# A change to a kernel

A Trainium2 kernel in raw Bass. Each change is traced through the code before it is run; then its result is given, and at the end why.

## The inputs

From the reference program:

~~~python
D_MODEL = 1024
BATCH = 1
SEQ = 256
DEPTH = 2
N_MIXERS = 2
N_SSM_LAYERS = (DEPTH + 1) // 2
N_ATTN_LAYERS = DEPTH // 2
SSM_WIDTH = D_MODEL
SSM_GROUP = 16
SSM_GROUPS = SSM_WIDTH // SSM_GROUP
SSM_STATE = 64
DT_MIN = 1e-3
DT_MAX = 1e-1
HEAD_DIM = 128
N_HEADS = D_MODEL // HEAD_DIM
ATTN_WIDTH = N_HEADS * HEAD_DIM
ROT_DIM = HEAD_DIM // 4
ROPE_THETA = 500000.0
MOBA_BLOCK = 256
MOBA_TOPK = 3
Q_CHUNK = 128
NORM_EPS = 1e-6
MLA_HEADS = 8
MLA_NOPE = 64
MLA_ROPE = 32
MLA_V = 64
MLA_Q_RANK = 256
MLA_KV_RANK = 128
Q_BLOCK = 128
CONV_CH = 512
CONV_WIDTH = 31
RET_HEADS = 4
RET_DK = 128
RET_DV = 256
RET_CHUNK = 128
FFN_HIDDEN = -(-8 * D_MODEL // (3 * 256)) * 256
N_BRANCH = 3
ROPE_BASE = 10000.0
EPS = 1e-6
IN_SPLITS = (MLA_Q_RANK, MLA_KV_RANK, MLA_ROPE, 2 * CONV_CH,
             RET_HEADS * RET_DK, RET_HEADS * RET_DK, RET_HEADS * RET_DV, RET_HEADS * RET_DV,
             N_BRANCH * D_MODEL)
_drawn_inputs = setup_inputs
def setup_inputs(seed=0):
    out = dict(first_inputs(seed))
    for name, value in second_inputs(seed + 1).items():
        if name != "x":
            out[name + "_2"] = value
    return out
def setup_inputs(seed=0):
    import zlib
    import numpy as np
    out = dict(_drawn_inputs(seed))
    spreads = {}
    factors = {'norm_g': 3.538,
     'ssm_a_re': 43.493,
     'ssm_b_glu': 8.0,
     'attn_q_gain': 8.0,
     'attn_k_gain': 8.0,
     'ln_ffn_post_2': 16.783,
     'mla_q_norm_2': 21.819,
     'mla_kv_norm_2': 8.0,
     'conv_ln_g_2': 22.512,
     'conv_ln_b_2': 23.856,
     'ret_gn_g_2': 27.552,
     'ln_mix_post_2': 8.0,
     'ln_ffn_pre_2': 3.658,
     'conv_b_dw_2': 8.0,
     'ret_decay_logits_2': 29.72}
    for name, (base, spread) in spreads.items():
        noise = np.random.default_rng([zlib.crc32(name.encode()), seed]).standard_normal(out[name].shape)
        drawn = base * np.exp(spread * noise) if base else spread * noise
        out[name] = __import__('jax').numpy.asarray(drawn.astype(out[name].dtype))
    for name, factor in factors.items():
        out[name] = (out[name] * factor).astype(out[name].dtype)
    return out
~~~

## The kernel

This version passes the check below. Parts that the changes do not touch are left out, as marked.

~~~python
import math
from contextlib import ExitStack
import numpy as np
import concourse.bass as bass
from concourse import mybir
F32 = mybir.dt.float32
F32R = mybir.dt.float32r
I32 = mybir.dt.int32
ALU = mybir.AluOpType
ACT = mybir.ActivationFunctionType
AX = mybir.AxisListType.X
P = 128
SEQ = 256
TT = SEQ // P
D = 1024
DT = D // P
EPS = 1e-6
GROUPS, GROUP, STATE = 64, 16, 64
SUB = 8
NSUB = SEQ // SUB
Q = GROUPS // 2
PARTS = 4
PQ = Q // PARTS
PCOLS = D // PARTS
JB = P // NSUB
GB = GROUPS // PARTS // JB
HEADS, HD = 8, 128
ROT = HD // 4
DEPTH2 = 2
MLA_H, NOPE, ROPE, MV = 8, 64, 32, 64
MQK = NOPE + ROPE
QR, KVR = 256, 128
CONV, TAPS = 512, 31
PAD = TAPS // 2
RH, RDK, RDV = 4, 128, 256
HID = 2816
HT = HID // P
# ... lines 38 to 114 left out
def build(nc, stream, consts, x_in, ssm_ab, ssm_ldt, ssm_bc, rows, qk_gain, positions, decay, conv_p, lat_gain, out):
    table, slots, _ = weight_plan()
    NS = len(slots)
    u_scr = nc.dram_tensor("u_scratch", [SEQ, D], F32, kind="Internal").ap()
    y_scr = nc.dram_tensor("y_scratch", [SEQ, D], F32, kind="Internal").ap()
    ctx = ExitStack()
    with ctx:
        def sb(name, shape, dt=F32, scope=None):
            return (scope or ctx).enter_context(nc.sbuf_tensor(name, shape, dt))
        def sem(name):
            return ctx.enter_context(nc.semaphore(name))
# ... lines 126 to 128 left out
        cst = sb("consts", [P, N_CONST])
# ... lines 130 to 137 stand in the diff
        minus_half = sb("minus_half", [P, 16])
        lg = sb("log_gamma", [P, 16])
        lgw = sb("log_gamma_work", [P, 6, 16])
        rcs = sb("ret_cos_sin", [P, 2, TT, RDK // 2])
# ... lines 142 to 147 stand in the diff
            ab = sb("ssm_ab", [P, 2, Q], F32, s1)
            pdt = sb("ssm_dt", [P, Q], F32, s1)
            par = sb("ssm_par", [P, 20, Q], F32, s1)
# ... lines 151 to 170 stand in the diff
            ev = sb("turn_step", [P, 4, Q], F32, s1)
            yT = hT
        with ExitStack() as s2:
# ... lines 174 to 190 left out
        with ExitStack() as s4:
# ... lines 192 to 204 left out
            gat = sb("gates_T", [P, 3, TT, D], F32, s4)
            with ExitStack() as s5:
                cT = sb("lat_T", [P, TT, QR + KVR + ROPE], F32, s5)
                cnT = sb("lat_norm_T", [P, TT, QR + KVR], F32, s5)
# ... lines 209 to 222 left out
        tp = [ctx.enter_context(nc.psum_tensor(f"turned{i}", [P, 512], F32)) for i in range(2)]
        mx = [ctx.enter_context(nc.psum_tensor(f"mixed{i}", [P, 512], F32)) for i in range(2)]
        consts_in, x_ld, ssm_in = sem("consts_in"), sem("x_in"), sem("ssm_in")
# ... lines 226 to 228 left out
        slot_used = sem("slots_used")
# ... lines 230 to 232 left out
        mixed = sem("mixed_ready")
# ... lines 234 to 236 left out
        rows_normed = sem("rows_normed")
# ... lines 238 to 248 left out
        toeplitz_zero = sem("toeplitz_zero")
        b_mats_made = sem("b_mats_made")
# ... lines 251 to 256 stand in the diff
        u_ordered = sem("u_ordered")
        u_groups_copied = sem("u_groups_copied")
        state_terms_read = sem("state_terms_read")
        states_made = sem("states_made")
        y_copied = sem("y_copied")
        gelu_in = sem("gelu_in")
        gelu_tanh_made = sem("gelu_tanh_made")
        gelu_made = sem("gelu_made")
# ... lines 265 to 267 left out
        glu_rows = sem("glu_rows")
# ... lines 269 to 276 left out
        attn_rows = sem("attn_rows")
# ... lines 278 to 282 left out
        outs_scaled = sem("outs_scaled")
# ... lines 284 to 286 left out
        lat_rows = sem("lat_rows")
# ... lines 288 to 316 left out
        ret_rows = sem("ret_rows")
# ... lines 318 to 321 left out
        merged = sem("merged")
# ... lines 323 to 327 left out
        ffn_tanh = sem("ffn_tanh")
        ffn_rows = sem("ffn_rows")
        decay_in = sem("decay_in")
        ssm_mats_in = sem("ssm_mats_in")
        u_sub_in = sem("u_sub_in")
        toeplitz_in = sem("toeplitz_in")
        y_stored = sem("y_stored")
        y_in = sem("y_in")
        qk_gain_in = sem("qk_gain_in")
        layer_params_in = sem("layer_params_in")
        out_stored = sem("out_stored")
        dve_steps = sem("dve_steps")
        pool_steps = sem("pool_steps")
        u_stored = [sem(f"u_stored{i}") for i in range(2)]
        mix_at, turn_at = {}, {}
# ... lines 343 to 399 left out
        def _(pe):
# ... lines 401 to 403 left out
            def f_tiles(chunk):
                if ".uq." in chunk:
                    return c_hi, c_lo, 0
                if ".ukv." in chunk:
                    return c_hi, c_lo, QR // P
                if ".down." in chunk:
# ... lines 410 to 416 stand in the diff
                    s = slots[pos]
                    c = table[s["chunk"]]
                    par, w = c["index"] % 2, s["width"]
                    hi, lo, k0 = f_tiles(s["chunk"])
                    first, last = pos == c["first"], pos == c["first"] + c["n"] - 1
                    pe.wait_ge(lo_made, pos + 1)
                    for t in range(TT):
                        if first and acc_user[par]:
                            who, value = reader_of(acc_user[par], t)
                            pe.wait_ge(who, value)
                        for kk in range(s["nk"]):
                            k = k0 + s["k"] + kk
                            wh = w_hi[:, pos % R, kk * w:(kk + 1) * w]
                            wl = w_lo[:, pos % R, kk * w:(kk + 1) * w]
                            xh, xl = (f[:, k, t * P:(t + 1) * P] for f in (hi, lo))
                            o = acc[par][t][:, 0:w]
                            pe.matmul(o, xh, wh, start=first and kk == 0, stop=False)
                            pe.matmul(o, xl, wh, start=False, stop=False)
                            i = pe.matmul(o, xh, wl, start=False, stop=last and kk == s["nk"] - 1)
                    i.then_inc(slot_used, 1)
                    acc_user[par] = s["chunk"]
                    pos += 1
            def mix(name, who, value):
                n = len(mix_at)
                mix_at[name] = (n, pos)
                if mix_user[n % 2]:
                    pe.wait_ge(mix_user[n % 2][0], mix_user[n % 2][1])
                mix_user[n % 2] = (who, value)
                return mx[n % 2]
            def turn(name, ktiles, src, ready, feeds=False):
                for k in range(0, ktiles, 2):
                    n = len(turn_at)
                    turn_at[f"{name}.{k // 2}"] = (n, pos)
# ... lines 450 to 456 stand in the diff
                    i.then_inc(turned, 1)
                    if feeds and k >= 4:
                        run(1)
                if feeds:
                    for back in range(min(2, ktiles // 2) - 1, -1, -1):
                        pe.wait_ge(turned_lo, len(turn_at) - back)
                        run(1)
            def split_made():
                pe.wait_ge(turned_lo, len(turn_at))
# ... lines 466 to 473 stand in the diff
                    b = mix(f"ssm{qd}.taps{e}", taps_copied, 2 * qd + e + 1)
                    rowsel = slice(64 * e, 64 * e + 64)
                    for q in range(PQ):
                        o = b[:, q * GROUP:(q + 1) * GROUP]
                        pe.matmul(o, bm[rowsel, 0, q, :], bc[rowsel, 2, :, PQ * qd + q], start=True, stop=False)
                        i = pe.matmul(o, bm[rowsel, 1, q, :], bc[rowsel, 3, :, PQ * qd + q], start=False, stop=True)
                    i.then_inc(mixed, 1)
                for n in range(4):
                    b = mix(f"ssm{qd}.bt{n}", b_T_copied, 4 * qd + n + 1)
                    for k in range(4):
# ... lines 484 to 491 stand in the diff
                    i = pe.transpose(b[:, g * P:(g + 1) * P], uo[:, g, :, :].rearrange("p m c -> p (m c)"), ident)
                i.then_inc(mixed, 1)
                pe.wait_ge(b_T_copied, 4 * (qd + 1))
                pe.wait_ge(u_groups_copied, qd + 1)
                b = mix(f"ssm{qd}.b", state_terms_read, qd + 1)
                for j in range(JB):
                    for g in range(GB):
# ... lines 499 to 516 stand in the diff
                for e in range(2):
                    rowsel = slice(64 * e, 64 * e + 64)
# ... lines 519 to 536 stand in the diff
                    nonlocal spare
# ... lines 538 to 540 left out
                for i in range(n_heads + 1):
# ... lines 542 to 565 left out
                    if i > 0:
# ... lines 567 to 573 left out
                        x.then_inc(mixed, 1)
            pe.wait_ge(attn_qk_roped, 8)
# ... lines 576 to 587 stand in the diff
                for n in range(2):
                    b = mix(f"L{l}.cin{n}", conv_in, 2 * l + n + 1)
# ... lines 590 to 593 left out
                    x.then_inc(mixed, 1)
# ... lines 595 to 608 left out
                for h in range(RH + 1):
                    if h < RH:
# ... lines 611 to 615 left out
                        x.then_inc(mixed, 1)
                    if h > 0:
                        pe.wait_ge(ret_scores, RH * l + h)
                        b = mix(f"L{l}.ro{h - 1}", ret_o_copied, RH * l + h)
                        for n in range(TT):
                            for m in range(TT):
                                x = pe.matmul(b[:, n * RDV:(n + 1) * RDV], r_s[:, (h - 1) % 2, m, n * P:(n + 1) * P],
# ... lines 623 to 629 stand in the diff
                    for k in range(4):
                        x = pe.transpose(b[:, k * P:(k + 1) * P], cacc[:, k, t * P:(t + 1) * P], ident)
                    x.then_inc(mixed, 1)
# ... lines 633 to 635 left out
                for n in range(2):
# ... lines 637 to 640 left out
                            x = pe.transpose(b[:, kk * SEQ + t * P:kk * SEQ + (t + 1) * P], gt[:, t, k * P:(k + 1) * P], ident)
# ... lines 642 to 664 stand in the diff
                sp.dma_start(pdt[64 * e:64 * e + 64, :], ssm_ldt[e, :].partition_broadcast(STATE)).then_inc(ssm_in, 16)
            sp.dma_start(posi[:, :], positions).then_inc(ssm_in, 16)
            sp.dma_start(cst[:, :], consts).then_inc(consts_in, 16)
            for s, d in enumerate(slots):
                n = d["nk"] * d["width"]
                if s >= R:
# ... lines 671 to 676 stand in the diff
        @block.scalar
        def _(act):
            pos = 0
            def make_hi(s):
                n = slots[s]["nk"] * slots[s]["width"]
                act.wait_ge(raw_in[s % R], 16 * (s // R + 1))
                if s >= R:
                    act.wait_ge(slot_used, s - R + 1)
                act.activation(w_hi[:, s % R, 0:n], raw[:, s % R, 0:n], ACT.Copy).then_inc(hi_made, 1)
            splits = splitter(make_hi)
            def take(name):
                n, p = mix_at[name]
                splits(p + R - 1)
                act.wait_ge(mixed, n + 1)
                return mx[n % 2]
            def run(n):
                nonlocal pos
                for name, end in chunks_ending(pos, pos + n):
                    splits(end + R - 1)
                    evac(name)
                pos += n
            def turn_hi(name, dst, ktiles, scale=1.0, k0=0):
                for k in range(0, ktiles, 2):
                    n, p = turn_at[f"{name}.{k // 2}"]
                    splits(p + R - 1)
                    act.wait_ge(turned, n + 1)
                    nk = min(2, ktiles - k)
                    act.activation(dst[:, k0 + k:k0 + k + nk, :], tp[n % 2][:, 0:nk * SEQ].rearrange("p (k t) -> p k t", t=SEQ),
                                   ACT.Copy, scale=scale).then_inc(turned_hi, 1)
# ... lines 706 to 717 left out
            def evac(name):
# ... lines 719 to 730 left out
                for t, b in enumerate(banks_of(act, name)):
# ... lines 732 to 773 left out
                    elif kind == "ffn.":
                        n = HT * l + 2 * i + t
                        if n >= 4:
                            act.wait_ge(ffn_rows, n - 3)
                        act.activation(ft[:, i % 2, t, :], b[:, 0:FCH], ACT.Tanh, scale=0.5).then_inc(ffn_tanh, 1)
            square_sums("hn", x_ld, 16, 0)
            act.wait_ge(ssm_in, 64)
# ... lines 781 to 783 left out
            act.wait_ge(angles, 1)
# ... lines 785 to 792 stand in the diff
                    if qd > 0:
                        act.wait_ge(toeplitz_in, 16 * SUB * qd)
# ... lines 795 to 813 stand in the diff
                        col = (2 * g + e) * GROUP
                        x = act.activation(yk[:, :, col:col + GROUP], b[:, g * P:(g + 1) * P].rearrange("p (l c) -> p l c", c=GROUP), ACT.Copy)
                    x.then_inc(y_copied, 1)
                act.wait_ge(y_copied, 2 * qd + 2)
                for j in range(JB):
                    col = qd * PCOLS + j * GB * GROUP
                    act.dma_start(y_scr[:, col:col + GB * GROUP].rearrange("(k l) d -> k l d", l=SUB),
                                  yk[32 * j:32 * j + 32, :, :]).then_inc(y_stored, 16)
# ... lines 822 to 841 stand in the diff
            turn_hi("yg", f_hi, DT, 0.125)
            run(8)
            square_sums("h1", x_updated, 3)
            turn_hi("h1", f_hi, DT)
            run(16)
            def heads(tag, n_heads, dk, qk, probs, probs_t, stt, base, masked, spare, per_gap):
# ... lines 848 to 852 left out
                for i in range(n_heads + 1):
# ... lines 854 to 861 left out
                    if i < n_heads:
                        b = take(f"{tag}.s{i}")
                        act.wait_ge(max_found, base + i + 1)
                        for t in range(TT):
                            src, col, scale = ((a_s[:, i % 2, t, :], t, 1.0) if masked else
# ... lines 867 to 925 left out
        def _(dve):
# ... lines 927 to 936 left out
            def take(name):
                n, p = mix_at[name]
                splits(p + R - 1)
                dve.wait_ge(mixed, n + 1)
                return mx[n % 2]
            def run(n):
                nonlocal pos
                for name, end in chunks_ending(pos, pos + n):
                    splits(end + R - 1)
                    evac(name)
                pos += n
            def turn_lo(name, hi, lo, ktiles, scale=1.0, k0=0):
                for k in range(0, ktiles, 2):
                    n, p = turn_at[f"{name}.{k // 2}"]
                    splits(p + R - 1)
                    dve.wait_ge(turned_hi, n + 1)
                    nk = min(2, ktiles - k)
                    dve.scalar_tensor_tensor(out=lo[:, k0 + k:k0 + k + nk, :].rearrange("p k t -> p (k t)"),
                                             in0=tp[n % 2][:, 0:nk * SEQ], scalar=scale,
                                             in1=hi[:, k0 + k:k0 + k + nk, :].rearrange("p k t -> p (k t)").bitcast(F32),
                                             op0=ALU.mult, op1=ALU.subtract).then_inc(turned_lo, 1)
            def stt(o, a, s, b, op0=ALU.mult, op1=ALU.mult):
                return dve.scalar_tensor_tensor(out=o, in0=a, scalar=s, in1=b, op0=op0, op1=op1)
            def tt(o, a, b, op):
                return dve.tensor_tensor(o, a, b, op)
# ... lines 962 to 978 left out
            def evac(name):
# ... lines 980 to 1040 left out
                if kind == "glu." and name[0] != "L":
                    for t in range(TT):
                        dve.wait_ge(glu_tanh, 2 * i + t + 1)
                        stt(yT[:, t, cols], junk[:, 512 * t:512 * (t + 1)], 1.0, yT[:, t, cols], ALU.add).then_inc(glu_rows_half, 1)
                        dve.wait_ge(glu_rows_half, 2 * i + t + 1)
                        tt(yT[:, t, cols], yT[:, t, cols], zT[:, t, cols], ALU.mult).then_inc(glu_rows, 1)
# ... lines 1047 to 1053 stand in the diff
            ang = flat[:, 0:N_ANG]
            turns_w, cos_w, sin_w = (flat[:, k * N_ANG:(k + 1) * N_ANG] for k in (1, 2, 3))
# ... lines 1056 to 1059 left out
            tt(ang[:, 0:Q], li, pdt[:, :], ALU.mult).then_inc(dve_steps, count())
# ... lines 1061 to 1067 left out
            for w, quarter in ((sin_w, 0.0), (cos_w, 0.25)):
# ... lines 1069 to 1078 left out
                if quarter:
                    ts(w, w, math.pi / 2, None, ALU.add).then_inc(dve_steps, count())
                    dve.wait_ge(dve_steps, count.n)
                last = ts(w, w, PI_IN, -PI_IN, ALU.min, ALU.max)
                if not quarter:
# ... lines 1084 to 1091 stand in the diff
            dve.tensor_copy(rcs[:, :, :, :].rearrange("p a t n -> p a (t n)"), both[:, :, Q:Q + RDK]).then_inc(dve_steps, count())
            dve.tensor_copy(mcs[:, :, :, :].rearrange("p a t n -> p a (t n)"), both[:, :, Q + RDK:N_ANG]).then_inc(dve_steps, count())
            dve.tensor_copy(par[:, 3:5, :], both[:, :, 0:Q]).then_inc(dve_steps, count())
# ... lines 1095 to 1130 left out
            for o, a, b, op in ((f_r, lr, li, ALU.add), (f_i, li, lr, ALU.subtract)):
# ... lines 1132 to 1135 left out
                dve.wait_ge(dve_steps, count.n)
                tt(o, t1, rden, ALU.mult).then_inc(dve_steps, count())
# ... lines 1138 to 1158 stand in the diff
                    if n == 1:
# ... lines 1160 to 1168 stand in the diff
                        i.then_inc(dve_steps, count())
            def scan_states(qd):
                b = take(f"ssm{qd}.b")
                dve.wait_ge(turns_made, 1)
                q0 = PQ * qd
                ec, es = (turn[:, c, q0:q0 + PQ, :] for c in range(2))
                br, bi = (b[:, c * PQ * NSUB:(c + 1) * PQ * NSUB].rearrange("p (q k) -> p q k", k=NSUB) for c in range(2))
                s0, s1_, s2__, s3_ = (sw[:, c, :, :] for c in range(4))
# ... lines 1177 to 1185 left out
                for o, x in ((s1_, s0), (s3_, s2__)):
                    dve.tensor_tensor_scan(f2(o), f2(rho[:, q0:q0 + PQ, :]), f2(x), 0.0, ALU.mult, ALU.add).then_inc(dve_steps, count())
                dve.wait_ge(dve_steps, count.n)
                if qd > 1:
                    dve.wait_ge(gelu_made, qd - 1)
                g0, g1 = (gw[:, t, :].rearrange("p (q k) -> p q k", k=NSUB) for t in range(2))
                tt(s0, s1_, ec, ALU.mult).then_inc(dve_steps, count())
                tt(s2__, s3_, es, ALU.mult).then_inc(dve_steps, count())
# ... lines 1194 to 1204 stand in the diff
                cols = slice(qd * PCOLS, (qd + 1) * PCOLS)
                y, u, gg = yT[:, :, cols], uT[:, :, cols], gw[:, :, :]
                dve.wait_ge(states_made, min(qd + 2, PARTS))
                if qd > 0:
                    dve.wait_ge(gelu_made, qd)
                tt(gg, u, g[:, cols].unsqueeze(1).broadcast_to([P, TT, PCOLS]), ALU.mult).then_inc(dve_steps, count())
# ... lines 1211 to 1217 left out
                tt(gg, gg, y, ALU.mult).then_inc(gelu_in, 1)
# ... lines 1219 to 1232 stand in the diff
            turn_lo("yg", f_hi, f_lo, DT, 0.125)
            run(8)
            def qk_norm_rope(i):
# ... lines 1236 to 1254 left out
                for t in range(TT):
                    cs = [cst[:, c + t * half:c + (t + 1) * half].unsqueeze(1).broadcast_to([P, 4, half]) for c in (C_COS1, C_SIN1)]
                    x1, x2 = v[t][:, :, 0:half], v[t][:, :, half:ROT]
# ... lines 1258 to 1505 left out
        def _(pool):
            count = Count()
            def tt(o, a, b, op):
                return pool.tensor_tensor(o, a, b, op)
# ... lines 1510 to 1532 left out
            pool.memset(turn[:, 1, :, 0:1], 0.0).then_inc(pool_steps, count())
            pool.tensor_copy(v[:, 0:2, :], u8).then_inc(pool_steps, count())
            pool.tensor_copy(rho[:, :, :], par[:, 12, :].unsqueeze(2).broadcast_to([P, Q, NSUB])).then_inc(pool_steps, count())
# ... lines 1536 to 1538 left out
            while n < NSUB:
# ... lines 1540 to 1546 stand in the diff
                    pool.wait_ge(pool_steps, count.n)
                    tt(turn[:, o, :, n:2 * n], w0, w1, op).then_inc(pool_steps, count())
                    pool.wait_ge(pool_steps, count.n)
                if 2 * n < NSUB:
# ... lines 1551 to 1554 left out
                    tt(v[:, 0, :], v[:, 2, :], v[:, 3, :], ALU.subtract).then_inc(pool_steps, count())
                    pool.tensor_scalar(v[:, 1, :], w0[:, :, 0:1].rearrange("p q k -> p (q k)"), 2.0, None, ALU.mult).then_inc(pool_steps, count())
                    pool.wait_ge(pool_steps, count.n)
# ... lines 1558 to 1569 stand in the diff
                        pool.wait_ge(pool_steps, count.n - 1)
                    elif qd > 0:
                        pool.wait_ge(c_mats_made, qd)
                    tt(tmp2[:, :, :, :], pi, x1, ALU.mult).then_inc(pool_steps, count())
                    pool.wait_ge(pool_steps, count.n)
                    i = tt(o[n], o[n], tmp2[:, :, :, :], op)
                    if n == 1:
# ... lines 1577 to 1604 stand in the diff
            pool.wait_ge(rows_normed, 4)
# ... lines 1606 to 1662 left out
        lat, conv = QR + KVR + ROPE, 2 * CONV
# ... lines 1664 to 1724 left out
~~~

## The check

Each version is built for the chip and then run in the instruction-level simulator with its race detector on. The run must end, and the outputs must be finite and agree with the reference within bounds. A version can fail by a data race, a semaphore race, a deadlock, NaN or inf, wrong values, a read of memory that it has not written, or a refusal by the build. The simulator fills memory that was never written with NaN and refuses most reads of bytes that still belong to an earlier tile. The race detector takes semaphore waits and drains, with what follows from them, as order. Queue order serves between TensorE's matmuls and transposes, except in the row-tile case below; on another engine it does not order a compute instruction's write after an earlier compute instruction's read, whatever the distance. It also counts as data races, when nothing orders them, two engines on one PSUM bank and 32-partition quadrant, reads included; two matmuls from different row tiles of one tiling mode into one bank and quadrant; and two Pool instructions in which different Q7 cores both read or both write the same 16 partitions, the cores being counted from each operand's start partition. A wait on an engine's compute instruction covers its earlier compute instructions. Most reads of SBUF or PSUM bytes last written under another tensor's name are refused, padding included.

## Change 1, to the kernel above

~~~diff
--- before.py
+++ after.py
@@ -130,8 +130,6 @@
         ident = cst[:, C_ID:C_ID + P]
         xT = sb("x_T", [P, TT, D])
         hT = sb("h_T", [P, TT, D])
-        f_hi = sb("act_F_hi", [P, DT, SEQ], F32R)
-        f_lo = sb("act_F_lo", [P, DT, SEQ], F32R)
         gains = sb("gains", [P, 2, D])
         junk = sb("junk", [P, D])
         stat = sb("stat", [P, 256])
@@ -142,6 +140,13 @@
         mcs = sb("mla_cos_sin", [P, 2, TT, ROPE // 2])
         posf = sb("positions_f", [P, TT])
         posi = sb("positions_i", [P, TT], I32)
+        with ExitStack() as s0:
+            f0_hi = sb("hn_F_hi", [P, DT, SEQ], F32R, s0)
+            f0_lo = sb("hn_F_lo", [P, DT, SEQ], F32R, s0)
+        with ExitStack() as s0:
+            mm = sb("toeplitz", [P, 2, SUB, PCOLS], F32, s0)
+        f_hi = sb("act_F_hi", [P, DT, SEQ], F32R)
+        f_lo = sb("act_F_lo", [P, DT, SEQ], F32R)
         with ExitStack() as s1:
             uT = sb("u_T", [P, TT, D], F32, s1)
             zT = sb("z_T", [P, TT, D], F32, s1)
@@ -151,20 +156,17 @@
             pw = sb("powers", [P, 2, SUB + 1, Q], F32, s1)
             pwb = sb("powers_reversed", [P, 2, SUB, Q], F32, s1)
             bc = sb("ssm_bc", [P, 4, GROUP, Q], F32, s1)
-            fb = sb("ssm_fb", [P, 2, GROUP, Q], F32, s1)
             turn = sb("turns", [P, 2, Q, NSUB], F32, s1)
             rho = sb("decays", [P, Q, NSUB], F32, s1)
             bm = sb("b_mats", [P, 2, PQ, SUB * GROUP], F32, s1)
-            cm = sb("c_mats", [P, 2, PQ, SUB * GROUP], F32, s1)
-            tmp = sb("mat_tmp", [P, PQ, SUB, GROUP], F32, s1)
+            cm = sb("c_mats", [P, 2, 2, PQ, SUB * GROUP], F32, s1)
             bt = sb("b_mats_T", [P, 2, PQ, P], F32, s1)
             kts = sb("taps_T", [P, PQ, 2, GROUP], F32, s1)
-            mm = sb("toeplitz", [P, SUB, PCOLS], F32, s1)
-            uk = sb("u_sub", [P, SUB, GB * GROUP], F32, s1)
+            uk = sb("u_sub", [P, 2, SUB, GB * GROUP], F32, s1)
             uo = sb("u_by_group", [P, GB, SUB, GROUP], F32, s1)
-            ug = sb("u_groups", [P, GB, P], F32, s1)
+            ug = sb("u_groups", [P, 2, GB, P], F32, s1)
             sw = sb("scan_work", [P, 4, PQ, NSUB], F32, s1)
-            st = sb("states", [P, 2, PQ, NSUB], F32, s1)
+            st = sb("states", [P, 2, 2, PQ, NSUB], F32, s1)
             yk = sb("y_sub", [P, SUB, GB * GROUP], F32, s1)
             gw = sb("gelu_work", [P, TT, PCOLS], F32, s1)
             tmp2 = sb("c_mat_tmp", [P, PQ, SUB, GROUP], F32, s1)
@@ -251,6 +253,7 @@
         c_mats_made = sem("c_mats_made")
         taps_copied = sem("taps_copied")
         b_T_copied = sem("b_T_copied")
+        y_ready = sem("y_ready")
         u_copied = sem("u_copied")
         z_tanh = sem("z_tanh")
         z_silu = sem("z_silu")
@@ -410,7 +413,7 @@
                     return h2_hi, h2_lo, 0
                 if ".conv_o." in chunk:
                     return f_hi, f_lo, 4
-                return f_hi, f_lo, 0
+                return (f0_hi, f0_lo, 0) if chunk.startswith("ssm_in") else (f_hi, f_lo, 0)
             def run(n):
                 nonlocal pos
                 for _ in range(n):
@@ -450,7 +453,7 @@
                     if n >= 2:
                         pe.wait_ge(turned_lo, n - 1)
                     for t in range(TT):
-                        who, value = ready(t)
+                        who, value = ready(t, k)
                         pe.wait_ge(who, value)
                         for kk in range(min(2, ktiles - k)):
                             i = pe.transpose(tp[n % 2][:, kk * SEQ + t * P:kk * SEQ + (t + 1) * P], src(t, k + kk), ident)
@@ -466,8 +469,8 @@
             def tiles_of(tensor):
                 return lambda t, k: tensor[:, t, k * P:(k + 1) * P]
             pe.wait_ge(consts_in, 16)
-            turn("hn", DT, tiles_of(hT), lambda t: (rows_normed, t + 1), True)
-            run(4)
+            turn("hn", DT, tiles_of(hT), lambda t, k: (rows_normed, t + 1), True)
+            run(12)
             def taps_and_turned_b(qd):
                 pe.wait_ge(b_mats_made, qd + 1)
                 for e in range(2):
@@ -484,8 +487,7 @@
                         c, q = divmod(4 * n + k, PQ)
                         i = pe.transpose(b[:, k * P:(k + 1) * P], bm[:, c, q, :], ident)
                     i.then_inc(mixed, 1)
-            taps_and_turned_b(0)
-            for qd in range(PARTS):
+            def state_terms(qd):
                 pe.wait_ge(u_ordered, qd + 1)
                 b = mix(f"ssm{qd}.u", u_groups_copied, qd + 1)
                 for g in range(GB):
@@ -499,18 +501,19 @@
                         q, e = 2 * j + g // 2, g % 2
                         for c in range(2):
                             i = pe.matmul(b[64 * e:64 * e + 64, (c * PQ + q) * NSUB:(c * PQ + q + 1) * NSUB],
-                                          bt[:, c, q, 64 * e:64 * e + 64], ug[:, g, j * NSUB:(j + 1) * NSUB],
+                                          bt[:, c, q, 64 * e:64 * e + 64], ug[:, qd % 2, g, j * NSUB:(j + 1) * NSUB],
                                           start=True, stop=True, skip_group_check=True)
                 i.then_inc(mixed, 1)
-                run(2)
+            def outputs(qd):
                 pe.wait_ge(toeplitz_in, 16 * SUB * (qd + 1))
-                banks = [mix(f"ssm{qd}.y{e}", y_copied, 2 * qd + e + 1) for e in range(2)]
                 for e in range(2):
+                    if qd > 0:
+                        pe.wait_ge(y_copied, 2 * qd - 1 + e)
                     for j in range(JB):
                         for g in range(e, GB, 2):
                             col = (GB * j + g) * GROUP
-                            o = banks[e][32 * j:32 * j + 32, (g // 2) * P:(g // 2 + 1) * P]
-                            pe.matmul(o, ug[:, g, j * NSUB:(j + 1) * NSUB], mm[:, :, col:col + GROUP],
+                            o = tp[e][32 * j:32 * j + 32, (g // 2) * P:(g // 2 + 1) * P]
+                            pe.matmul(o, ug[:, qd % 2, g, j * NSUB:(j + 1) * NSUB], mm[:, qd % 2, :, col:col + GROUP],
                                       start=(g == e), stop=False, skip_group_check=True)
                 pe.wait_ge(states_made, qd + 1)
                 pe.wait_ge(c_mats_made, qd + 1)
@@ -519,18 +522,24 @@
                     for j in range(JB):
                         for g in range(e, GB, 2):
                             q = 2 * j + g // 2
-                            o = banks[e][32 * j:32 * j + 32, (g // 2) * P:(g // 2 + 1) * P]
+                            o = tp[e][32 * j:32 * j + 32, (g // 2) * P:(g // 2 + 1) * P]
                             for c in range(2):
-                                i = pe.matmul(o, st[rowsel, c, q, :], cm[rowsel, c, q, :], start=False,
+                                i = pe.matmul(o, st[rowsel, qd % 2, c, q, :], cm[rowsel, qd % 2, c, q, :], start=False,
                                               stop=(c == 1), skip_group_check=True)
-                    i.then_inc(mixed, 1)
+                    i.then_inc(y_ready, 1)
+            taps_and_turned_b(0)
+            state_terms(0)
+            for qd in range(PARTS):
                 if qd + 1 < PARTS:
                     taps_and_turned_b(qd + 1)
-            turn("y", DT, tiles_of(yT), lambda t: (gelu_made, PARTS), True)
+                    state_terms(qd + 1)
+                outputs(qd)
+            pe.wait_ge(y_copied, 2 * PARTS)
+            turn("y", DT, tiles_of(yT), lambda t, k: (gelu_made, k // 2 + 1), True)
             run(4)
-            turn("yg", DT, tiles_of(yT), lambda t: (glu_rows, 2 + t + 1), True)
+            turn("yg", DT, tiles_of(yT), lambda t, k: (glu_rows, 2 * (k // 4) + t + 1), True)
             run(4)
-            turn("h1", DT, tiles_of(hT), lambda t: (rows_normed, 2 + t + 1), True)
+            turn("h1", DT, tiles_of(hT), lambda t, k: (rows_normed, 2 + t + 1), True)
             run(12)
             def heads(tag, n_heads, dk, dv, src_q, src_k, src_v, qk, probs, probs_t, base, masked, v_ready, spare, per_gap):
                 def fill_gap():
@@ -576,12 +585,12 @@
             heads("attn", HEADS, HD, HD, lambda t, h: qT[:, t, h * HD:(h + 1) * HD],
                   lambda t, h: kT[:, t, h * HD:(h + 1) * HD], lambda t, h: vT[:, t, h * HD:(h + 1) * HD],
                   a_qk, a_p, a_pt, 0, True, lambda h: 2 * (h // 4) + 2, 16, 1)
-            turn("attn_o", DT, tiles_of(hT), lambda t: (attn_rows, t + 1), True)
+            turn("attn_o", DT, tiles_of(hT), lambda t, k: (attn_rows, t + 1), True)
             run(4)
             for l in range(DEPTH2):
-                turn(f"L{l}.h", DT, tiles_of(hT), lambda t: (rows_normed, 4 + 4 * l + t + 1), True)
+                turn(f"L{l}.h", DT, tiles_of(hT), lambda t, k: (rows_normed, 4 + 4 * l + t + 1), True)
                 run(8)
-                turn(f"L{l}.lat", 3, tiles_of(cnT), lambda t: (lat_rows, 2 * l + t + 1))
+                turn(f"L{l}.lat", 3, tiles_of(cnT), lambda t, k: (lat_rows, 2 * l + t + 1))
                 split_made()
                 run(12)
                 pe.wait_ge(conv_glu_rows, TT * (l + 1))
@@ -623,7 +632,7 @@
                                               rv[:, m, (h - 1) * RDV:h * RDV], start=(m == 0), stop=(m == TT - 1))
                         x.then_inc(mixed, 1)
                 turn(f"L{l}.mo", 4, lambda t, k: mo[:, t, 2 * k:2 * k + 2, :].rearrange("p h d -> p (h d)"),
-                     lambda t: (outs_scaled, 2 * (HEADS + MLA_H * (l + 1))))
+                     lambda t, k: (outs_scaled, 2 * (HEADS + MLA_H * (l + 1))))
                 pe.wait_ge(conv_summed, l + 1)
                 for t in range(TT):
                     b = mix(f"L{l}.cback{t}", conv_normed, 2 * l + t + 1)
@@ -642,23 +651,31 @@
                     x.then_inc(mixed, 1)
                 pe.wait_ge(conv_split, l + 1)
                 run(4)
-                turn(f"L{l}.ro", DT, tiles_of(hT), lambda t: (ret_rows, 2 * l + t + 1), True)
+                turn(f"L{l}.ro", DT, tiles_of(hT), lambda t, k: (ret_rows, 2 * l + t + 1), True)
                 run(4)
-                turn(f"L{l}.merged", DT, lambda t, k: gat[:, 0, t, k * P:(k + 1) * P], lambda t: (merged, 4 * (l + 1)), True)
+                turn(f"L{l}.merged", DT, lambda t, k: gat[:, 0, t, k * P:(k + 1) * P], lambda t, k: (merged, 4 * l + 2 * (k // 4) + t + 1), True)
                 run(4)
-                turn(f"L{l}.h2", DT, tiles_of(hT), lambda t: (rows_normed, 6 + 4 * l + t + 1), True)
+                turn(f"L{l}.h2", DT, tiles_of(hT), lambda t, k: (rows_normed, 6 + 4 * l + t + 1), True)
                 for c in range(HT // 2 + 1):
                     if 0 < c < HT // 2:
                         run(4)
                     if c > 0:
                         turn(f"L{l}.hid{c - 1}", 2, lambda t, k: fh[:, (c - 1) % 2, t, k * P:(k + 1) * P],
-                             lambda t: (ffn_rows, HT * l + 2 * c - 1 + t))
+                             lambda t, k: (ffn_rows, HT * l + 2 * c - 1 + t))
                 run(10)
                 split_made()
                 run(12)
             assert pos == NS, (pos, NS)
         @block.sync
         def _(sp):
+            def load_u(qd):
+                sp.wait_ge(u_stored[qd // 2], 16 * TT)
+                if qd > 1:
+                    sp.wait_ge(u_ordered, qd - 1)
+                for j in range(JB):
+                    col = qd * PCOLS + j * GB * GROUP
+                    sp.dma_start(uk[32 * j:32 * j + 32, qd % 2, :, :],
+                                   u_scr[:, col:col + GB * GROUP].rearrange("(k m) d -> k m d", m=SUB)).then_inc(u_sub_in, 16)
             sp.dma_start(xT[:, :, :], x_in).then_inc(x_ld, 16)
             sp.dma_start(ab[:, :, :], ssm_ab).then_inc(ssm_in, 16)
             for e in range(2):
@@ -671,6 +688,17 @@
                     sp.wait_ge(lo_made, s - R + 1)
                 src = stream[d["off"]:d["off"] + P * n].rearrange("(p n) -> p n", p=P)
                 sp.dma_start(raw[:, s % R, 0:n], src).then_inc(raw_in[s % R], 16)
+                if s == 9:
+                    for qd in range(2):
+                        load_u(qd)
+                if s == 18:
+                    for qd in range(2, PARTS):
+                        load_u(qd)
+                    for qd in range(PARTS):
+                        sp.wait_ge(y_stored, 16 * JB * (qd + 1))
+                        cols = slice(qd * PCOLS, (qd + 1) * PCOLS)
+                        for t in range(TT):
+                            sp.dma_start(yT[:, t, cols], y_scr[t * P:(t + 1) * P, cols]).then_inc(y_in, 16)
             sp.wait_ge(x_normed, 4 * DEPTH2)
             sp.dma_start(out, xT[:, :, :]).then_inc(out_stored, 16)
             sp.wait_ge(out_stored, 16)
@@ -785,8 +813,8 @@
             flat = sw[:, :, :, :].rearrange("p a q k -> p (a q k)")
             act.activation(flat[:, 2 * N_ANG:4 * N_ANG], flat[:, 2 * N_ANG:4 * N_ANG], ACT.Sin).then_inc(sines, 1)
             splits(R - 1)
-            turn_hi("hn", f_hi, DT)
-            run(8)
+            turn_hi("hn", f0_hi, DT)
+            run(16)
             def taps_and_turned_b(qd):
                 for e in range(2):
                     b = take(f"ssm{qd}.taps{e}")
@@ -795,19 +823,20 @@
                     act.activation(kts[:, :, e, :], b[:, 0:PQ * GROUP].rearrange("p (q c) -> p q c", c=GROUP),
                                    ACT.Copy).then_inc(taps_copied, 1)
                 act.wait_ge(taps_copied, 2 * qd + 2)
-                if qd > 0:
-                    act.wait_ge(mixed, mix_at[f"ssm{qd - 1}.y1"][0] + 1)
+                if qd > 1:
+                    act.wait_ge(y_ready, 2 * qd - 2)
                 act.wait_ge(toeplitz_zero, 1)
                 taps = kts[:, :, :, :].rearrange("p q e c -> p (q e c)")
                 for s in range(SUB):
-                    act.dma_start(mm[0:GROUP * (s + 1), s, :], taps[GROUP * (SUB - 1 - s):P, :]).then_inc(toeplitz_in, 16)
+                    act.dma_start(mm[0:GROUP * (s + 1), qd % 2, s, :], taps[GROUP * (SUB - 1 - s):P, :]).then_inc(toeplitz_in, 16)
                 for n in range(4):
                     b = take(f"ssm{qd}.bt{n}")
                     act.activation(bt[:, n // 2, 4 * (n % 2):4 * (n % 2) + 4, :], b[:, :].rearrange("p (q c) -> p q c", c=P),
                                    ACT.Copy).then_inc(b_T_copied, 1)
             def y_out(qd):
                 for e in range(2):
-                    b = take(f"ssm{qd}.y{e}")
+                    act.wait_ge(y_ready, 2 * qd + e + 1)
+                    b = tp[e]
                     if qd > 0:
                         act.wait_ge(y_stored, 16 * JB * qd)
                     for g in range(GB // 2):
@@ -822,20 +851,24 @@
             def gelu_tanh(qd):
                 act.wait_ge(gelu_in, qd + 1)
                 act.activation(gw[:, :, :], gw[:, :, :], ACT.Tanh, scale=math.sqrt(2.0 / math.pi)).then_inc(gelu_tanh_made, 1)
-            taps_and_turned_b(0)
-            for qd in range(PARTS):
+            def u_groups(qd):
                 act.wait_ge(u_sub_in, 16 * JB * (qd + 1))
                 if qd > 0:
                     act.wait_ge(mixed, mix_at[f"ssm{qd - 1}.u"][0] + 1)
-                act.activation(uo[:, :, :, :], uk[:, :, :].rearrange("p m (g c) -> p g m c", c=GROUP), ACT.Copy).then_inc(u_ordered, 1)
+                act.activation(uo[:, :, :, :], uk[:, qd % 2, :, :].rearrange("p m (g c) -> p g m c", c=GROUP), ACT.Copy).then_inc(u_ordered, 1)
                 b = take(f"ssm{qd}.u")
-                act.activation(ug[:, :, :], b[:, :].rearrange("p (g k) -> p g k", k=P), ACT.Copy).then_inc(u_groups_copied, 1)
+                if qd > 1:
+                    act.wait_ge(y_ready, 2 * qd - 2)
+                act.activation(ug[:, qd % 2, :, :], b[:, :].rearrange("p (g k) -> p g k", k=P), ACT.Copy).then_inc(u_groups_copied, 1)
+            taps_and_turned_b(0)
+            u_groups(0)
+            for qd in range(PARTS):
+                if qd + 1 < PARTS:
+                    taps_and_turned_b(qd + 1)
+                    u_groups(qd + 1)
                 if qd > 0:
                     gelu_tanh(qd - 1)
-                run(2)
                 y_out(qd)
-                if qd + 1 < PARTS:
-                    taps_and_turned_b(qd + 1)
             gelu_tanh(PARTS - 1)
             turn_hi("y", f_hi, DT, 0.5)
             run(8)
@@ -1047,7 +1080,7 @@
             dve.memset(minus_half[:, :], -0.5).then_inc(minus_half_set, 1)
             dve.memset(pw[:, 0, 0, :], 1.0).then_inc(dve_steps, count())
             dve.memset(pw[:, 1, 0, :], 0.0).then_inc(dve_steps, count())
-            dve.memset(st[:, :, :, 0:1], 0.0).then_inc(dve_steps, count())
+            dve.memset(st[:, :, :, :, 0:1], 0.0).then_inc(dve_steps, count())
             dve.wait_ge(consts_in, 16)
             dve.wait_ge(ssm_in, 64)
             flat = sw[:, :, :, :].rearrange("p a q k -> p (a q k)")
@@ -1084,8 +1117,7 @@
                     last.then_inc(dve_steps, count())
             last.then_inc(angles, 1)
             apply_norm(0, "norm0")
-            turn_lo("hn", f_hi, f_lo, DT)
-            dve.memset(mm[:, :, :], 0.0).then_inc(toeplitz_zero, 1)
+            turn_lo("hn", f0_hi, f0_lo, DT)
             dve.wait_ge(sines, 1)
             dve.wait_ge(ssm_mag, 1)
             both = flat[:, 2 * N_ANG:4 * N_ANG].rearrange("p (a n) -> p a n", a=2)
@@ -1138,21 +1170,24 @@
                 dve.wait_ge(dve_steps, count.n)
             dve.wait_ge(ssm_mats_in, 16)
             fbb = [f.unsqueeze(1).broadcast_to([P, GROUP, Q]) for f in (f_r, f_i)]
-            w = [junk[:, 0:512].rearrange("p (c q) -> p c q", q=Q), junk[:, 512:1024].rearrange("p (c q) -> p c q", q=Q)]
-            for o, b0, b1, op in ((fb[:, 0, :, :], 0, 1, ALU.subtract), (fb[:, 1, :, :], 1, 0, ALU.add)):
-                tt(w[0], bc[:, b0, :, :], fbb[0], ALU.mult).then_inc(dve_steps, count())
-                tt(w[1], bc[:, b1, :, :], fbb[1], ALU.mult).then_inc(dve_steps, count())
-                dve.wait_ge(dve_steps, count.n)
-                tt(o, w[0], w[1], op).then_inc(dve_steps, count())
-                dve.wait_ge(dve_steps, count.n)
+            w = [x[:, n:n + 512].rearrange("p (c q) -> p c q", q=Q) for x in (junk, flat) for n in (0, 512)]
+            tt(w[0], bc[:, 0, :, :], fbb[0], ALU.mult).then_inc(dve_steps, count())
+            tt(w[1], bc[:, 1, :, :], fbb[1], ALU.mult).then_inc(dve_steps, count())
+            tt(w[2], bc[:, 1, :, :], fbb[0], ALU.mult).then_inc(dve_steps, count())
+            tt(w[3], bc[:, 0, :, :], fbb[1], ALU.mult).then_inc(dve_steps, count())
+            dve.wait_ge(dve_steps, count.n)
+            tt(bc[:, 0, :, :], w[0], w[1], ALU.subtract).then_inc(dve_steps, count())
+            tt(bc[:, 1, :, :], w[2], w[3], ALU.add).then_inc(dve_steps, count())
+            dve.wait_ge(dve_steps, count.n)
             ts(bc[:, 3, :, :], bc[:, 3, :, :], -1.0, None, ALU.mult).then_inc(c_negated, 1)
             dve.wait_ge(c_negated, 1)
             def b_mats(qd):
                 if qd > 0:
                     dve.wait_ge(mixed, mix_at[f"ssm{qd - 1}.bt3"][0] + 1)
                 q0 = PQ * qd
+                tmp = junk[:, :].rearrange("p (q m c) -> p q m c", m=SUB, c=GROUP)
                 pr, pi = (pwb[:, c, :, q0:q0 + PQ].rearrange("p m q -> p q m").unsqueeze(3).broadcast_to([P, PQ, SUB, GROUP]) for c in range(2))
-                fr, fi = (fb[:, c, :, q0:q0 + PQ].rearrange("p c q -> p q c").unsqueeze(2).broadcast_to([P, PQ, SUB, GROUP]) for c in range(2))
+                fr, fi = (bc[:, c, :, q0:q0 + PQ].rearrange("p c q -> p q c").unsqueeze(2).broadcast_to([P, PQ, SUB, GROUP]) for c in range(2))
                 o = [bm[:, c, :, :].rearrange("p q (m c) -> p q m c", c=GROUP) for c in range(2)]
                 for n, (x0, x1, op) in enumerate(((fr, fi, ALU.subtract), (fi, fr, ALU.add))):
                     tt(o[n], pr, x0, ALU.mult).then_inc(dve_steps, count())
@@ -1160,9 +1195,9 @@
                         dve.wait_ge(dve_steps, count.n - 1)
                     elif qd > 0:
                         dve.wait_ge(b_mats_made, qd)
-                    tt(tmp[:, :, :, :], pi, x1, ALU.mult).then_inc(dve_steps, count())
+                    tt(tmp, pi, x1, ALU.mult).then_inc(dve_steps, count())
                     dve.wait_ge(dve_steps, count.n)
-                    i = tt(o[n], o[n], tmp[:, :, :, :], op)
+                    i = tt(o[n], o[n], tmp, op)
                     if n == 1:
                         i.then_inc(b_mats_made, 1)
                     else:
@@ -1194,11 +1229,11 @@
                 tt(g0, s3_, ec, ALU.mult).then_inc(dve_steps, count())
                 tt(g1, s1_, es, ALU.mult).then_inc(dve_steps, count())
                 dve.wait_ge(dve_steps, count.n)
-                if qd > 0:
-                    dve.wait_ge(mixed, mix_at[f"ssm{qd - 1}.y1"][0] + 1)
+                if qd > 1:
+                    dve.wait_ge(y_ready, 2 * qd - 2)
                 n = NSUB - 1
-                tt(st[:, 0, :, 1:], s0[:, :, 0:n], s2__[:, :, 0:n], ALU.subtract).then_inc(dve_steps, count())
-                tt(st[:, 1, :, 1:], g0[:, :, 0:n], g1[:, :, 0:n], ALU.add).then_inc(states_made, 1)
+                tt(st[:, qd % 2, 0, :, 1:], s0[:, :, 0:n], s2__[:, :, 0:n], ALU.subtract).then_inc(dve_steps, count())
+                tt(st[:, qd % 2, 1, :, 1:], g0[:, :, 0:n], g1[:, :, 0:n], ALU.add).then_inc(states_made, 1)
             def gelu(qd):
                 dve.wait_ge(y_in, 16 * TT * (qd + 1))
                 g = gain_row(dve, "d_skip")
@@ -1219,14 +1254,16 @@
                 dve.wait_ge(gelu_tanh_made, qd + 1)
                 stt(y, gg, 1.0, y, ALU.add).then_inc(gelu_made, 1)
             b_mats(0)
-            run(8)
+            run(16)
+            dve.wait_ge(slot_used, 16)
+            dve.memset(mm[:, :, :, :], 0.0).then_inc(toeplitz_zero, 1)
+            b_mats(1)
             for qd in range(PARTS):
                 scan_states(qd)
-                if qd + 1 < PARTS:
-                    b_mats(qd + 1)
+                if qd + 2 < PARTS:
+                    b_mats(qd + 2)
                 if qd > 0:
                     gelu(qd - 1)
-                run(2)
             gelu(PARTS - 1)
             turn_lo("y", f_hi, f_lo, DT, 0.5)
             run(8)
@@ -1540,7 +1577,7 @@
                 a_r, a_i = (turn[:, c, :, 0:n] for c in range(2))
                 b_r, b_i = (v[:, c, :].unsqueeze(2).broadcast_to([P, Q, n]) for c in range(2))
                 w0, w1 = (x[:, 0:Q * n].rearrange("p (q k) -> p q k", k=n) for x in (
-                    cm[:, 0, :, :].rearrange("p q n -> p (q n)"), cm[:, 1, :, :].rearrange("p q n -> p (q n)")))
+                    cm[:, 0, 0, :, :].rearrange("p q n -> p (q n)"), cm[:, 0, 1, :, :].rearrange("p q n -> p (q n)")))
                 for o, x, y, op in ((0, b_r, b_i, ALU.subtract), (1, b_i, b_r, ALU.add)):
                     tt(w0, a_r, x, ALU.mult).then_inc(pool_steps, count())
                     tt(w1, a_i, y, ALU.mult).then_inc(pool_steps, count())
@@ -1558,12 +1595,12 @@
                 n *= 2
             pool.memset(ev[:, 3, 0:1], 0.0).then_inc(turns_made, 1)
             def c_mats(qd):
-                if qd > 0:
-                    pool.wait_ge(mixed, mix_at[f"ssm{qd - 1}.y1"][0] + 1)
+                if qd > 1:
+                    pool.wait_ge(y_ready, 2 * qd - 2)
                 q0 = PQ * qd
                 pr, pi = (pw[:, c, 1:SUB + 1, q0:q0 + PQ].rearrange("p m q -> p q m").unsqueeze(3).broadcast_to([P, PQ, SUB, GROUP]) for c in range(2))
                 cr, ci = (bc[:, c, :, q0:q0 + PQ].rearrange("p c q -> p q c").unsqueeze(2).broadcast_to([P, PQ, SUB, GROUP]) for c in (2, 3))
-                o = [cm[:, c, :, :].rearrange("p q (m c) -> p q m c", c=GROUP) for c in range(2)]
+                o = [cm[:, qd % 2, c, :, :].rearrange("p q (m c) -> p q m c", c=GROUP) for c in range(2)]
                 for n, (x0, x1, op) in enumerate(((cr, ci, ALU.add), (ci, cr, ALU.subtract))):
                     tt(o[n], pr, x0, ALU.mult).then_inc(pool_steps, count())
                     if n == 1:
@@ -1577,28 +1614,12 @@
                         i.then_inc(c_mats_made, 1)
                     else:
                         i.then_inc(pool_steps, count())
-            def load_u(qd):
-                pool.wait_ge(u_stored[qd // 2], 16 * TT)
-                if qd > 0:
-                    pool.wait_ge(u_ordered, qd)
-                for j in range(JB):
-                    col = qd * PCOLS + j * GB * GROUP
-                    pool.dma_start(uk[32 * j:32 * j + 32, :, :],
-                                   u_scr[:, col:col + GB * GROUP].rearrange("(k m) d -> k m d", m=SUB)).then_inc(u_sub_in, 16)
             pool.wait_ge(c_negated, 1)
             pool.wait_ge(powers_made, 1)
             c_mats(0)
-            load_u(0)
             load_gain(2)
-            for qd in range(PARTS):
-                if qd + 1 < PARTS:
-                    load_u(qd + 1)
-                pool.wait_ge(y_stored, 16 * JB * (qd + 1))
-                for t in range(TT):
-                    cols = slice(qd * PCOLS, (qd + 1) * PCOLS)
-                    pool.dma_start(yT[:, t, cols], y_scr[t * P:(t + 1) * P, cols]).then_inc(y_in, 16)
-                if qd + 1 < PARTS:
-                    c_mats(qd + 1)
+            for qd in range(1, PARTS):
+                c_mats(qd)
             load_gain(3)
             load_gain(4)
             roots_of_norm(1)
~~~

### Trace

1. Hunks, in order.
- Buffers: `f0_hi`/`f0_lo` open and close a scope, `mm` (now `[P, 2, SUB, PCOLS]`) opens and closes another, then `f_hi`/`f_lo` are allocated. `fb` and `tmp` go; `cm`, `uk`, `ug`, `st` gain a 2-deep axis.
- New semaphore `y_ready`. `f_tiles` sends `ssm_in` chunks to f0.
- PE: `ready(t, k)`; `run(12)`; the loop becomes `state_terms`/`outputs`, with y in `tp[e]` rather than `mx`.
- SP: `load_u` moves here from Pool, at slots 9 and 18; the y loads move too.
- ACT: `run(16)`, parity indices, `y_ready` waits, new loop order.
- DVE: memset of `mm` moved after `run(16)` and `slot_used` 16; `fb` folded into `bc`; `tmp` is now `junk`; `b_mats` runs two ahead.
- Pool: `cm` parity; the loads are removed.

2. Overlay. f0_hi and f0_lo take 8*256*4 = 8192 bytes each, and `mm` takes 2*8*256*4 = 16384, so all three names can share the same bytes. Does `mm` overwrite f0 while PE reads it? `turn("hn", ..., True)` runs 2 slots inside its loop and 2 after it, then `run(12)` makes 16, and DVE has `dve.wait_ge(slot_used, 16)` before the memset. The DVE's own reads in `turn_lo` precede PE's `turned_lo` wait, which precedes slot_used 16. The memset covers both halves before any ACT DMA, by `act.wait_ge(toeplitz_zero, 1)`. `f_hi` is next written by `turn_hi("y")` after `turned`, which PE issues after outputs(3). These orders hold.

3. `mm` halves. The DMAs of qd=2 write half 0, last read by outputs(0). The wait is `y_ready` 2*2-2 = 2, and outputs(0) raises exactly 2. qd=3 waits for 4, outputs(1)'s last. The `ug`, `st` and `cm` writers use the same number. qd=0 and 1 use fresh halves. The zeros above each written row range survive because each s always writes rows `0:GROUP * (s + 1)`. `kts` is reused only after `toeplitz_in` 128*qd (16*SUB*qd), so those increments never overlap a later set.

4. PSUM. Are `tp` banks free at outputs(0)? The feeds tail waits `turned_lo` 4, the last reader of "hn". For outputs(qd), e, the wait is `2 * qd - 1 + e`: qd=1 gives 1 and 2, which y_out(0) raises. `pe.wait_ge(y_copied, 2 * PARTS)` guards turn "y". The mx sequence has eight mixes per qd: taps0 of qd=1 is n=8 and waits on n=6 (`u_groups_copied` 1), while taps1 is n=9 and waits on n=7 (`state_terms_read` 1, from scan 0). Both arrive.

5. `bt` is single. ACT writes bt(1) after taking `ssm1.bt0`, which PE issues after state_terms(0), so its reads are covered. `uo` is guarded by mixed for `ssm{qd-1}.u`.

6. `uk` buffers and their semaphore. JB = 128//32 = 4, so each `load_u` issues four DMAs of 16, or 64. At s == 9:
`for qd in range(2): load_u(qd)`.
load_u(0) and load_u(1) both wait only `u_stored[0]`; the `u_ordered` wait has the guard `if qd > 1`. So eight DMAs are outstanding together, all with `.then_inc(u_sub_in, 16)`. The first reader is ACT u_groups(0): `act.wait_ge(u_sub_in, 16 * JB * (qd + 1))`, which is 64. Can increments of load_u(1) meet that 64? Up to 128 can arrive, in any mix. Is issue order on SP's queue enough? The Trainium skill's DMA page says completion is not FIFO per issuing engine, and that two DMAs in flight on one semaphore let a wait pass before the earlier data has landed. Nothing separates the two sets.

7. Does the removed code show what was lost? It had `if qd > 0: pool.wait_ge(u_ordered, qd)`: load_u(1) waited for u_ordered 1, which follows ACT's wait for 64, so each set began after the previous had fully counted. The new `u_ordered, qd - 1` protects the buffer parity but not the count. Continue: load_u(3) waits u_ordered 2, with load_u(2) possibly outstanding against the wait for 192. Only the last wait, 256, is the full total. So up to three of the four waits may be ambiguous. The consequence would be ACT reading `uk[:, 0]` before some of load_u(2)'s rows have landed.

8. y loads. `y_in` is shared too. The loads of qd+1 need y_stored of qd+1, made by ACT after `gelu_tanh(qd)`, which waits `gelu_in` qd+1, which DVE raises after `y_in` 32*(qd+1). These sets are serialised, unlike u.

9. Stream blocking. SP stops at slot 9 until u is stored and at slot 18 until the y loads are issued. ACT needs `splits(p + R - 1)` with p = 16 at its takes; R and the bound's meaning are in left-out lines. The constant 18 fits R=4 with an exclusive bound or R=3 with an inclusive one; the printed lines do not decide it. Otherwise PE, ACT and DVE advance: DVE's b_mats(1) precedes scan 0, so PE's taps(1) is fed; ACT's u_groups(1) precedes y_out(0), as PE's state_terms(1) precedes outputs(0).

10. Scratch. `w[2]`, `w[3]` in `flat` reach column 1024, and sw holds 4*8*32 = 1024. bc 0 and 1 are overwritten only after the four products are waited for. `tmp` in `junk` is 8*8*16 = 1024 columns. ACT now runs the z evacuations alongside b_mats(0); whether they write `junk` is in left-out lines.

11. Weighing. The overlay, parity and PSUM changes close. The u loads do not: two outstanding load sets increment `u_sub_in` while ACT waits for an intermediate value. That is a wait different increments can meet, on every schedule in which the second set is issued freely, and a data race on `uk` is its shadow. The stream stall and the `junk` overlap remain lesser unknowns. The forecast is a semaphore race on `u_sub_in`.

Verdict before the run: it fails with a semaphore race (chance of passing: 14 in 100).

### Result

The version failed with a semaphore race.

~~~text
SemaphoreRace: Activation (I-8066) waits for semaphore $213 u_sub_in >= 192, which can be met by SP (I-7133) (incremented it to 144), SP (I-7134) (incremented it to 160), SP (I-7135) (incremented it to 176), SP (I-7136) (incremented it to 192) and also by SP (I-7139) (incremented it to 208), SP (I-7140) (incremented it to 224), SP (I-7141) (incremented it to 240), SP (I-7142) (incremented it to 256): on hardware the wait may pass after either.
~~~

## Trying a fix

Step 7 found this fault. ACT's wait for 192 is u_groups(2): load_u(2) supplies 144 to 192, load_u(3) supplies 208 to 256. `u_ordered` 2 orders neither before load_u(3). One wait inside `load_u` also separates the sets behind the waits for 64 and 128.

~~~diff
--- before.py
+++ after.py
@@ -671,4 +671,6 @@
             def load_u(qd):
                 sp.wait_ge(u_stored[qd // 2], 16 * TT)
+                if qd > 0:
+                    sp.wait_ge(u_sub_in, 16 * JB * qd)
                 if qd > 1:
                     sp.wait_ge(u_ordered, qd - 1)
~~~

Each later set now starts after all 64 increments of the previous set, so no wait for 64, 128 or 192 can be met by a later set. SP waits only for DMAs that it has already issued, which adds no cycle and no semaphore. The two `uk` halves and the load-ahead remain. Hidden faults may still show: `junk` shared by `b_mats` and unprinted evacuations, gain loads moved earlier, or SP stopping at slot 9 or 18. Chance of passing: 66 in 100.

The patched version passed the check.

The pass confirms that holding each u load set until the previous one has counted fully closes the race; the patched version was not run on a chip. The patch cures the fault, with more order than one semaphore per buffer would need: two u load sets can no longer be in flight together, and SP's later stream loads are held meanwhile. Both `uk` halves remain, and load_u(1) need not wait for `u_ordered` 1. The forecast's `junk` and gain-load risks rested on left-out lines.

## Why change 1 failed

An increment that a wait did not count is safe if it is ordered after that wait or after the increments that the wait counted; load_u(3)'s were neither for the wait for 192. The Trainium skill's DMA page gives the reason: completion is not FIFO per issuing engine, and stale data was seen on trn2 where DMAs in flight shared a semaphore. Before the change, `pool.wait_ge(u_ordered, qd)` kept each set behind ACT's wait for the previous one. Without that order a chip could read stale `uk`; this was not run on one.

The trace in hindsight. The forecast was right. Step 6 found the shared counter, and step 7 named the reported pair. Step 7's "three of the four waits" counts too many: the message shows only the wait for 192, and ACT had passed its waits for 64 and 128 before it.

Steps 9 and 10 rested partly on left-out lines (R, the bound in `splits`, the evacuations); step 9 rightly left the reading of 18 open. The patched version keeps the SP stops at slots 9 and 18 and `tmp` in `junk`, and its pass settles both for the simulator only.

To carry over. When a change lets a second set of DMAs start before the first has fully counted, check each intermediate wait on their shared semaphore. Order the second set after the wait that reads the first's count, or make it wait for the first's full count itself, or, to keep both in flight, give each in-flight buffer its own semaphore and recount the thresholds.
